# A change to a kernel

A Trainium2 kernel in raw Bass. Each change is traced through the code before it is run; then its result is given, and at the end why.

## The inputs

From the reference program:

~~~python
D_MODEL = 1024
BATCH = 1
SEQ = 256
DEPTH = 2
D_MIX = D_MODEL
GLA_HEADS = 4
GLA_DV = D_MIX // 2 // GLA_HEADS
GLA_DK = GLA_DV // 2
GLA_RANK = 16
GLA_GATE_NORM = 16.0
HG_HEADS = 4
HG_DK = 128
HG_DV = D_MIX // 2 // HG_HEADS
CHUNK = 64
D_FF_DENSE = 2816
N_EXPERTS = 8
TOP_K = 2
D_FF_EXPERT = 3584
PLE_DIM = 256
EPS = 1e-6
HEAD_EPS = 1e-5
F_MIN = 1e-6
GLA_QK = GLA_HEADS * GLA_DK
GLA_V = GLA_HEADS * GLA_DV
HG_K = HG_HEADS * HG_DK
HG_V = HG_HEADS * HG_DV
IN_SPLIT_SIZES = (GLA_QK, GLA_QK, GLA_V, GLA_V, GLA_RANK, GLA_RANK,
                  HG_K, HG_K, HG_K, HG_V, HG_V)
D_IN_PROJ = sum(IN_SPLIT_SIZES)
kernel_name = "hybrid_gla_hgrn2_moe_bidir_encoder"
_drawn_inputs = setup_inputs
def setup_inputs(seed: int = 0) -> dict:
    key = jax.random.key(seed)
    ks = jax.random.split(key, 24)
    f32 = jnp.float32
    def nrm(k, shape, fan_in):
        return jax.random.normal(k, shape, f32) * (fan_in ** -0.5)
    def gain(k, shape):
        return 1.0 + 0.05 * jax.random.normal(k, shape, f32)
    n_dense = (DEPTH + 1) // 2
    n_moe = DEPTH // 2
    return {
        "x": jax.random.normal(ks[0], (BATCH, SEQ, D_MODEL), f32),
        "p": jax.random.normal(ks[1], (DEPTH, BATCH, SEQ, PLE_DIM), f32),
        "w_in": nrm(ks[2], (DEPTH, D_MODEL, D_IN_PROJ), D_MODEL),
        "gla_wg2": nrm(ks[3], (DEPTH, 2, GLA_RANK, GLA_QK), GLA_RANK),
        "gla_bg": 0.1 * jax.random.normal(ks[4], (DEPTH, 2, GLA_QK), f32),
        "hg_lb_logits": jax.random.normal(ks[5], (DEPTH, 2, HG_K), f32),
        "gla_onorm": gain(ks[6], (DEPTH, GLA_DV)),
        "hg_onorm": gain(ks[7], (DEPTH, HG_DV)),
        "w_out": nrm(ks[8], (DEPTH, D_MIX, D_MODEL), D_MIX),
        "norm_mix": gain(ks[9], (DEPTH, D_MODEL)),
        "norm_ffn": gain(ks[10], (DEPTH, D_MODEL)),
        "w_dense_gate": nrm(ks[11], (n_dense, D_MODEL, D_FF_DENSE), D_MODEL),
        "w_dense_up": nrm(ks[12], (n_dense, D_MODEL, D_FF_DENSE), D_MODEL),
        "w_dense_down": nrm(ks[13], (n_dense, D_FF_DENSE, D_MODEL), D_FF_DENSE),
        "w_router": nrm(ks[14], (n_moe, D_MODEL, N_EXPERTS), D_MODEL),
        "w_exp_gate": nrm(ks[15], (n_moe, N_EXPERTS, D_MODEL, D_FF_EXPERT), D_MODEL),
        "w_exp_up": nrm(ks[16], (n_moe, N_EXPERTS, D_MODEL, D_FF_EXPERT), D_MODEL),
        "w_exp_down": nrm(ks[17], (n_moe, N_EXPERTS, D_FF_EXPERT, D_MODEL), D_FF_EXPERT),
        "w_ple_proj": nrm(ks[18], (DEPTH, PLE_DIM, D_MODEL), PLE_DIM),
        "w_ple_gate": nrm(ks[19], (DEPTH, D_MODEL, D_MODEL), D_MODEL),
        "norm_ple": gain(ks[20], (DEPTH, D_MODEL)),
        "norm_final": gain(ks[21], (D_MODEL,)),
    }
def setup_inputs(seed=0):
    import zlib
    import numpy as np
    out = dict(_drawn_inputs(seed))
    spreads = {}
    factors = {}
    for name, (base, spread) in spreads.items():
        noise = np.random.default_rng([zlib.crc32(name.encode()), seed]).standard_normal(out[name].shape)
        drawn = base * np.exp(spread * noise) if base else spread * noise
        out[name] = __import__('jax').numpy.asarray(drawn.astype(out[name].dtype))
    for name, factor in factors.items():
        out[name] = (out[name] * factor).astype(out[name].dtype)
    return out
~~~

## The kernel

This version passes the check below. Parts that the changes do not touch are left out, as marked.

~~~python
from contextlib import ExitStack
import concourse.bass as bass
import numpy as np
from concourse import mybir
F32 = mybir.dt.float32
BF16 = mybir.dt.bfloat16
F32R = mybir.dt.float32r
I32 = mybir.dt.int32
U32 = mybir.dt.uint32
ACT = mybir.ActivationFunctionType
ALU = mybir.AluOpType
P = 128
D = 1024
T = 256
NT = T // P
KD = D // P
DEPTH = 2
EPS, HEAD_EPS, F_MIN = 1e-6, 1e-5, 1e-6
LN_F_MIN = -13.815510557964274
CHUNK = 64
RANK = 16
FF_DENSE, FF_EXPERT, NE, PLE = 2816, 3584, 8, 256
CAP = 128
NJMAX = NE + 3
FG = 256
RING = 6
SLOT = 2048
SPLIT_RING = 3
SUB = 8
SUB_SCALE = 2.0 ** -14
LEVELS = (8, 16, 32)
SPLIT = dict(gq=0, gk=256, gv=512, gr=1024, glr=1536, hq=1568, hff=2080, hfb=2592, hv=3104, hr=3616)
PROJ = [("gr", 0, "tok", "a"), ("gr", 1, "tok", "a"), ("hr", 0, "tok", "a"), ("hr", 1, "tok", "a"),
# ... lines 34 to 40 stand in the diff
O_ID = O_MASK + 7 * P
O_IOTA = O_ID + P
O_TRI = O_IOTA + P
O_ONE = O_TRI + P
O_RST = O_ONE + P
NCONST = O_RST + T
HEADS = [[(u, 64 * hh, 64, 2 * u + hh) for hh in range(2)] for u in range(2)] + \
        [[(u, 0, P, 4 + u - 2)] for u in range(2, 6)]
PAIRS = [[(hd, t) for hd in heads for t in range(NT)] for heads in HEADS]
GROUPS_OF = [2 * len(p) for p in PAIRS]
NGROUP = sum(GROUPS_OF)
GROUP0 = [sum(GROUPS_OF[:u]) for u in range(6)]
def shape_constants(np):
# ... lines 54 to 67 left out
def product_order():
    order = [("rows", "v")]
    for L in range(DEPTH):
# ... lines 71 to 73 left out
        order += [((part, piece, L), engine) for part, piece, _, engine in PROJ]
# ... lines 75 to 85 left out
    for L in range(DEPTH):
# ... lines 87 to 91 left out
def numbered(order, taking):
    taken, place = {"a": 0, "v": 0}, {}
    for name, engine in taking:
        taken[engine] += 1
        place[name] = taken[engine]
    return {name: (n + 1, engine, place[name]) for n, (name, engine) in enumerate(order)}
# ... lines 98 to 100 left out
FIRST_PART = [D // 2, 3 * FG, D // 2, 3 * FG, 3 * FG, D // 2, 3 * FG]
def trunk_kernel(nc, x, p, w_in, gla_wg2, gla_bg, hg_lb_logits, gla_onorm, hg_onorm, w_out, norm_mix,
# ... lines 103 to 105 left out
    with ctx:
# ... lines 107 to 120 left out
        hn = sb("hn", [P, NT, D])
# ... lines 122 to 124 left out
        (W,), (X,) = shared([("W", [P, SPLIT_RING, 2, SLOT], F32R)], [("X", [P, SPLIT_RING, 8, 2, T], F32)])
        assert 8 * 2 * T == 2 * SLOT
        (V, SR, Q, K, G), (SG, HS, HH, HL, VH, VL, YH, YL, PICK, PICKT) = shared(
            [("V", [P, NT, D], F32), ("SR", [P, NT, D], F32), ("Q", [P, 6, T], F32), ("K", [P, 2, 6, T], F32),
             ("G", [P, 2, 6, T], F32)],
# ... lines 130 to 132 left out
        NF = G[:, 0, 0:4, :].rearrange("p a b -> p (a b)")
# ... lines 134 to 136 left out
        LB = sb("LB", [P, 4, 8])
# ... lines 138 to 182 left out
        emptied = {"a": sem("emptied_by_scalar"), "v": sem("emptied_by_vector")}
# ... lines 184 to 196 left out
        forget_ready = sem("forget_ready")
        logf_ready = sem("logf_ready")
        softplus_step = sem("softplus_step")
        sums_ready = sem("sums_ready")
        edge_ready = sem("edge_ready")
        diff_ready = sem("diff_ready")
# ... lines 203 to 244 left out
        ND = FF_DENSE // FG
        NG = FF_EXPERT // FG
        assert ND % 2 == 1 and NG % 2 == 0 and (3 * NG) % RING == 0
        UNITS = []
        for L in range(DEPTH):
            UNITS += [("in", L, part, piece) for part, piece, form, _ in PROJ if form != "decay"]
# ... lines 251 to 266 left out
        def decayed(L, u):
            last = U0[("in", L, "hv", 1)]
            return X2[:, :, :, :] if u % 3 == 2 else X[:, (last - 2 + u % 3) % SPLIT_RING, :, :, :]
        def masked_scores(L, n):
            slot = U0[("in", L, "hv", 1)] % SPLIT_RING
# ... lines 272 to 280 left out
        def _(sp):
# ... lines 282 to 300 left out
            def source(u):
                if u[0] == "in":
                    c = SPLIT[u[2]] + u[3] * FG
                    return col_view(w_in[u[1]])[:, :, c:c + FG]
                if u[0] == "out":
                    return col_view(w_out[u[1]])[:, :, u[2] * FG:(u[2] + 1) * FG]
                if u[0] in ("dg", "du"):
                    w = w_dense_gate if u[0] == "dg" else w_dense_up
                    return col_view(w[0])[:, :, u[1] * FG:(u[1] + 1) * FG]
                if u[0] == "dd":
                    return w_dense_down[0, u[1] * FG:(u[1] + 1) * FG, :].rearrange("(k p) n -> p k n", p=P)
                if u[0] == "pp":
                    return w_ple_proj[u[1]].rearrange("(k p) n -> p k n", p=P)
                return col_view(w_ple_gate[u[1]])[:, :, u[2] * FG:(u[2] + 1) * FG]
# ... lines 315 to 328 left out
            def job_loads(e, j):
                def gate(f, n, i):
                    load(UE + n, gate_v[:, bass.ds(e, 1), :, bass.ds(f * FG, FG)].rearrange("p e k f -> p (e k) f"),
                         3 * NG * j + RING * i)
                def up(f, n, i):
                    load(UE + n, up_v[:, bass.ds(e, 1), :, bass.ds(f * FG, FG)].rearrange("p e k f -> p (e k) f"),
# ... lines 335 to 358 left out
            for t in range(NT):
                sp.wait_ge(out_ready, t + 1)
                sp.dma_start(out[0, t * P:(t + 1) * P, :], hn[:, t, :]).then_inc(out_done, 16)
            sp.wait_ge(out_done, 16 * NT)
        def used(eng, u):
            if u[0] in ("dg", "du"):
                eng.wait_ge(gu_full[u[0] == "du"], u[1] + 1)
            elif u[0] == "dd":
                eng.wait_ge(down_done, u[1] + 1)
            else:
                name = {"in": lambda: (u[2], u[3], u[1]), "out": lambda: ("mix", u[1], u[2]),
                        "pp": lambda: ("pp", u[1], 3), "pg": lambda: ("pg", u[1], u[2])}[u[0]]()
                eng.wait_ge(filled, number[name][0])
        def data(eng, name):
            _, engine, n = number[name]
            eng.wait_ge(emptied[engine], n)
        @block.tensor
        def _(pe):
# ... lines 377 to 392 left out
            def turn_norm(r, first_bank, before=None):
                pe.wait_ge(scale_ready, r + 1)
                for b in range(4):
                    if before is not None:
                        data(pe, before[b])
# ... lines 398 to 403 left out
            def columns(bank, w, count=2, arrival=None):
                for c in range(count):
                    for k in range(KD):
                        if arrival is not None and c == 0 and k % 2 == 0:
                            data(pe, arrival + (k // 2,))
# ... lines 409 to 411 left out
            def tokens(bank, w, act, kt=KD, at=slice(0, FG), arrival=None):
                for t in range(NT):
                    for k in range(kt):
                        if arrival is not None and t == 0 and k % 2 == 0:
                            data(pe, arrival + (k // 2,))
                        last = three(bank[:, t * FG:(t + 1) * FG], parts(act, ALL, k, slice(t * P, (t + 1) * P)),
# ... lines 418 to 421 left out
            def project(L):
# ... lines 423 to 429 left out
                for i, (part, piece, form, _) in enumerate(PROJ):
                    before = held[i] if i < 8 else PROJ[i - 8][:2] + (L,)
                    if before is not None:
                        data(pe, before)
                    bank = psum[PROJ_BANK[part, piece]]
                    if form == "low":
                        last = columns(bank, cols(split(U0[("in", L, part, piece)])), 1)
                    elif form == "decay":
                        data(pe, ("glr", 0, L))
                        pe.wait_ge(wg2_in, 16 * 2 * DEPTH)
                        for u in range(2):
                            last = mm(bank[:, u * T:(u + 1) * T], WG2[:, L, piece, u * P:(u + 1) * P], GLT[:, :],
                                      start=True, stop=True)
                    else:
                        w = cols(split(U0[("in", L, part, piece)]))
                        arrival = ("normT", 3 * L) if i == 0 else None
# ... lines 446 to 452 stand in the diff
                    n = L * NGROUP + g
                    if n >= 4:
                        pe.wait_ge(masked, n - 3)
                    c = 0
                    for keys, k_ap, q_ap in ins:
                        last = mm(psum[4 + n % 4][keys, c * P:(c + 1) * P], k_ap, q_ap, start=True, stop=True)
                        c += keys.stop == P
                    last.then_inc(score_full, 1)
                def weighted(g, sources, head, t, first, final):
                    n = L * NGROUP + g
                    if g % 2:
                        pe.wait_ge(masked, n + 1)
# ... lines 465 to 467 left out
                    for c, s in enumerate(sources):
                        last = mm(o, masked_scores(L, n)[:, c * P:(c + 1) * P], V[:, s, head * P:(head + 1) * P],
# ... lines 470 to 498 left out
            def mix_out(L):
                for b in range(4):
                    pe.wait_ge(y_ready, 3 * L + max(b, 1))
                    transposes(psum[4 + b], lambda kk, t: hn[:, t, (2 * b + kk) * P:(2 * b + kk + 1) * P])
# ... lines 503 to 505 left out
            def dense():
                for n in range(4):
                    data(pe, ("mix", 0, n))
# ... lines 509 to 538 left out
            def route():
                for k in range(KD):
                    if k % 2 == 0:
                        data(pe, ("normT", 4, k // 2))
# ... lines 543 to 547 left out
                data(pe, "logitsT")
# ... lines 549 to 560 left out
            def gather(j):
                pe.wait_ge(hn_ready, 2)
                pe.wait_ge(pick_ready, 2 * j + 2)
                for k in range(KD):
                    for t in range(NT):
                        for part in (NH, NL):
                            last = mm(psum[2 + k // 4][:, (k % 4) * P:(k % 4 + 1) * P],
                                      part[:, t, k * P:(k + 1) * P], PICK[:, t, :],
                                      start=(t == 0 and part is NH), stop=(t == NT - 1 and part is NL))
                    if k % 4 == 3:
                        last.then_inc(gather_full, 1)
            def job(j):
# ... lines 573 to 578 left out
                def gate_or_up(f, half, which, n, on, wait):
# ... lines 580 to 582 left out
                    for k in range(KD):
                        last = three(psum[4 + 2 * half + which][:, 0:FG], parts((VH, VL), ALL, k), parts(w, ALL, k),
# ... lines 585 to 625 left out
                gather(j + 1)
# ... lines 627 to 632 left out
            def ple(L, base, further, jobs=0):
# ... lines 634 to 637 left out
                for n in range(4):
                    tokens(psum[first + n], w, (PH[:, L, :, :], PL[:, L, :, :]), 2,
                           slice(n * FG, (n + 1) * FG)).then_inc(filled, 1)
                turn_norm(3 * L + 2, 4 - first)
                for n in range(4):
                    if n:
                        data(pe, ("normT", 3 * L + 2, n))
                    tokens(psum[4 - first + n], cols(split(base + 1 + n, further)), (XH, XL),
                           arrival=None if n else ("normT", 3 * L + 2)).then_inc(filled, 1)
            for L in range(DEPTH):
                project(L)
                scan(L)
                mix_out(L)
                turn_norm(3 * L + 1, 4, [("yT", L, b) for b in range(4)])
                if L == 0:
                    dense()
# ... lines 654 to 662 stand in the diff
        def both_ways(t, offset, m, step):
            return part_of(t, offset, [[step + m, 2], [2 * m, T // (2 * m)], [1, m]])
        @block.scalar
        def _(act):
            fn = nc.scalar.activation
            def take(name, bank):
                act.wait_ge(filled, number[name][0])
                return psum[bank]
            def high(n, turns=0):
                act.wait_ge(slot_full[n % RING], 16 * (n // RING + 1) + 16 * turns)
                fn(W[:, n % SPLIT_RING, 0, :], ring[:, n % RING, :], ACT.Copy).then_inc(high_ready, 1)
            def follow(u):
                used(act, u)
                high(U0[u] + SPLIT_RING)
            def scaled_high(name, first_bank, column):
                for b in range(4):
                    bank = take(name + (b,), first_bank + b)
                    for c in range(2):
                        col = column(2 * b + c)
                        last = fn(XH[:, 2 * b + c, :], bank[:, c * T:(c + 1) * T], ACT.Copy, scale=RC[:, col:col + 1])
                    last.then_inc(xh_ready, 1)
            def squares_of(r, part):
                c = (0, FIRST_PART[r], D)[part:part + 2]
                for t in range(NT):
                    fn(hn[:, t, c[0]:c[1]], h[:, t, c[0]:c[1]], ACT.Square,
# ... lines 688 to 694 left out
            def norm_last(r):
                fn(WARM[:, 1:2], WARM[:, 0:1], ACT.Sqrt)
# ... lines 697 to 699 left out
                act.wait_ge(mean_ready, r + 1)
                fn(STAT[:, 4, r, :], STAT[:, 3, r, :], ACT.Sqrt).then_inc(root_ready, 1)
            def head_squares(L, bank, unit):
                act.wait_ge(av_done, L * NGROUP + GROUP0[unit] + GROUPS_OF[unit])
                for head in (2 * bank, 2 * bank + 1):
                    for t in range(NT):
                        n = 4 * bank + 2 * t + head % 2
                        fn(hn[:, t, head * P:(head + 1) * P], head_output(head, t), ACT.Square,
                           accum_out=HST[:, 0, n:n + 1]).then_inc(osq, 1)
            def mixer(L):
                last_unit = U0[("in", L, "hv", 1)]
                for part, piece, form, engine in PROJ:
# ... lines 712 to 718 stand in the diff
                            fn(Q[:, 2 + 2 * piece:4 + 2 * piece, :], two, ACT.Silu).then_inc(emptied["a"], 1)
                        else:
                            d, u = (0 if part == "hff" else 1), 2 + 2 * piece
                            fn(G[:, d, u:u + 2, :], two, ACT.Sigmoid)
# ... lines 723 to 737 stand in the diff
                for d, place, c in ((0, 0, 1), (0, 3, 2), (1, 1, 2), (1, 2, 1)):
                    fn(EF[:, d, :, place], TOT[:, d, :, c], ACT.Exp).then_inc(edge_ready, 1)
                for u in range(6):
                    n, xb = L * 6 + u, decayed(L, u)
                    act.wait_ge(diff_ready, 5 * n + 1)
                    fn(xb[:, 1, :, :], xb[:, 0, :, :], ACT.Exp, scale=-1.0).then_inc(exp_ready, 1)
                    fn(xb[:, 0, :, :], xb[:, 0, :, :], ACT.Exp).then_inc(exp_ready, 1)
                    for i, m in enumerate(LEVELS):
                        act.wait_ge(diff_ready, 5 * n + 2 + i)
                        for role in range(2):
                            v = xb[:, 2 + i, role, :]
                            fn(v, v, ACT.Exp, scale=1.0 if role else -1.0).then_inc(exp_ready, 1)
                    fn(xb[:, 5, :, :], G[:, :, u, :], ACT.Exp).then_inc(exp_ready, 1)
                    act.wait_ge(diff_ready, 5 * n + 5)
                    fn(xb[:, 6, :, :], xb[:, 6, :, :], ACT.Exp).then_inc(exp_ready, 1)
# ... lines 753 to 756 left out
                fn(HST[:, 2, 0:12], HST[:, 1, 0:12], ACT.Sqrt).then_inc(oroot, 1)
                act.wait_ge(score_full, L * NGROUP + GROUP0[4])
                high(last_unit + 1)
                act.wait_ge(score_full, L * NGROUP + GROUP0[5])
                high(last_unit + 2)
                head_squares(L, 3, 5)
                act.wait_ge(omean, 2 * L + 2)
                fn(HST[:, 2, 12:16], HST[:, 1, 12:16], ACT.Sqrt).then_inc(oroot, 1)
                scaled_high(("yT", L), 4, lambda k: (C_GON if k < 4 else C_HON) + L)
                high(last_unit + 3)
# ... lines 767 to 771 left out
            def dense():
                first = U0[("dg", 0)]
                def step(f, half, turns, wait):
# ... lines 775 to 778 left out
                    fn(SG[:, half, :], psum[4 + 2 * half][:, :], ACT.Silu).then_inc(silu_ready, 1)
                    if not isinstance(f, int) or f:
                        high(n, turns)
                    else:
                        high(first + 3)
                    act.wait_ge(gu_full[1], f + 1)
                    high(n + 1 if not isinstance(f, int) or f else first + 4, turns)
# ... lines 786 to 788 left out
                    fn(HH[:, half, :], HS[:, half, :], ACT.Copy).then_inc(hh_ready, 1)
                    if not isinstance(f, int) or f:
                        act.wait_ge(down_done, f)
                        high(n + 2, turns)
# ... lines 793 to 801 left out
                high(first + 3 * ND + 2)
            def gather_high(j):
                for b in range(2):
                    act.wait_ge(gather_full, 2 * j + b + 1)
                    for k in range(4 * b, 4 * b + 4):
                        c = C_FFN + KD + k
                        last = fn(VH[:, k, :], psum[2 + b][:, (k % 4) * P:(k % 4 + 1) * P], ACT.Copy,
                                  scale=RC[:, c:c + 1])
                    last.then_inc(vh_ready, 1)
            def job(j):
                base, jt = NG * j, 3 * NG // RING * j
                def silu(f, half, wait):
# ... lines 814 to 816 left out
                    fn(SG[:, half, 0:FG], psum[4 + 2 * half][:, 0:FG], ACT.Silu).then_inc(e_silu, 1)
                def turned(f, half, wait):
# ... lines 819 to 821 left out
                    fn(HH[:, half, 0:FG], psum[2 + half][:, 0:FG], ACT.Copy).then_inc(e_hh, 1)
                def step(f, half, n, turns, wait, turned_wait):
                    silu(f, half, wait)
                    turned(f - 1, 1 - half, turned_wait)
                    high(UE + n, turns)
                    act.wait_ge(e_up, base + f + 1)
                    high(UE + n + 1, turns)
                    act.wait_ge(e_down, base + f)
                    high(UE + n + 2, turns)
                act.wait_ge(pickT_full, j + 1)
                fn(PICKT[:, :], psum[2][:, 0:T], ACT.Copy).then_inc(pickT_ready, 1)
                silu(0, 0, False)
                high(UE + 3, jt)
                act.wait_ge(e_up, base + 1)
                high(UE + 4, jt)
# ... lines 837 to 843 left out
                high(UE + 3 * NG - 1, jt)
                act.wait_ge(e_up, base + NG)
                high(UE + 3 * NG, jt)
                turned(NG - 1, 1, True)
                act.wait_ge(e_down, base + NG - 1)
                high(UE + 3 * NG + 1, jt)
                act.wait_ge(e_down, base + NG)
                for c in range(2):
                    fn(YH[:, c * 512:(c + 1) * 512], psum[c][:, :], ACT.Copy).then_inc(yh_ready, 1)
                gather_high(j + 1)
                high(UE + 3 * NG + 2, jt)
            def ple(L, base, turns):
                act.wait_ge(filled, number[("pp", L, 3)][0])
                high(base + SPLIT_RING, turns)
                scaled_high(("normT", 3 * L + 2), 4 if L else 0, lambda k: C_PLE + KD * L + k)
                for n in range(4):
                    if n == 3:
                        norm_first(3 * L + 3)
                    bank = take(("pg", L, n), (4 if L else 0) + n)
                    if n >= 2:
                        data(act, ("pp", L, n - 2))
                    fn(SG[:, n % 2, :], bank[:, :], ACT.Sigmoid).then_inc(emptied["a"], 1)
                    if n < (1 if L else 3):
                        high(base + SPLIT_RING + 1 + n, turns)
# ... lines 868 to 873 stand in the diff
                    norm_last(3 * L)
# ... lines 875 to 881 stand in the diff
                    for n in range(1, SPLIT_RING):
                        high(n)
                    act.wait_ge(lb_shifted, 1)
                    fn(LBX[:, 3:5, :], LBX[:, 1:3, :], ACT.Exp).then_inc(lb_exp, 1)
                    fn(WRH[:, :, :], WR[:, :, :], ACT.Copy).then_inc(router_high, 1)
                mixer(L)
                scaled_high(("normT", 3 * L + 1), 4, lambda k: C_FFN + KD * L + k)
                if L == 0:
                    dense()
                    further = 0
                else:
                    act.wait_ge(filled, number["logitsT"][0])
                    for t in range(NT):
                        fn(NH[:, t, :], h[:, t, :], ACT.Copy, scale=STAT[:, 2, 4, t:t + 1]).then_inc(nh_ready, 1)
                    act.wait_ge(rt_shift, 1)
                    for t in range(NT):
                        fn(RT[:, 2, t * 8:(t + 1) * 8], RT[:, 1, t * 8:(t + 1) * 8], ACT.Exp,
# ... lines 899 to 911 left out
        def _(pool):
            for L in range(DEPTH):
                for u in range(6):
                    n, xb = L * 6 + u, decayed(L, u)
                    def times(dst, src, other, ready):
                        pool.wait_ge(exp_ready, 10 * n + ready)
                        nc.gpsimd.tensor_tensor(dst, src, other, ALU.mult).then_inc(decayed_ready, 1)
                    for i, m in enumerate(LEVELS):
                        v = both_ways(xb, (2 + i) * 2 * T, m, 0)
                        times(v, v, both_ways(K, u * T, m, 6 * T), 3 + 2 * i)
# ... lines 922 to 924 left out
                    times(xb[:, 6, :, :], xb[:, 6, :, :], K[:, :, u, :], 10)
# ... lines 926 to 936 left out
        def _(dve):
            tt, ts, stt = nc.vector.tensor_tensor, nc.vector.tensor_scalar, nc.vector.scalar_tensor_tensor
# ... lines 939 to 946 left out
            def low(n, further=0):
                dve.wait_ge(high_ready, n + 1 + further)
                s = n % SPLIT_RING
                tt(W[:, s, 1, :], ring[:, n % RING, :], W[:, s, 0, :].bitcast(F32), ALU.subtract).then_inc(split_ready, 1)
            def reciprocal_root(r):
                dve.wait_ge(squares, 4 * r + 4)
                link(tt(STAT[:, 2, r, :], STAT[:, 0, r, :], STAT[:, 1, r, :], ALU.add))
                ts(STAT[:, 3, r, :], STAT[:, 2, r, :], 1.0 / D, EPS, ALU.mult, ALU.add).then_inc(mean_ready, 1)
                dve.wait_ge(root_ready, r + 1)
                link(nc.vector.reciprocal(STAT[:, 2, r, :], STAT[:, 4, r, :]))
                if r < 6:
                    for t in range(NT):
                        last = ts(SCALE[:, t, :], ident, STAT[:, 2, r, t:t + 1], None, ALU.mult)
                    last.then_inc(scale_ready, 1)
            nc.vector.memset(WARM[:, :], 0.0)
            nc.vector.memset(WG2[:, :, :, :], 0.0).then_inc(zeroed, 1)
            nc.vector.memset(ZB[:, :], 0.0)
            nc.vector.memset(JF[:, :], 0.0)
            nc.vector.memset(JC[:, :, :], 0.0)
            link(nc.vector.memset(EF[:, :, :, :], 1.0))
# ... lines 967 to 972 stand in the diff
                    dve.wait_ge(xh_ready, HIGH_BEFORE[name] + b + 1)
                    bank = take(name + (b,), first_bank + b)
                    for c in range(2):
                        col = column(2 * b + c)
                        last = stt(XL[:, 2 * b + c, :], bank[:, c * T:(c + 1) * T], RC[:, col:col + 1],
                                   XH[:, 2 * b + c, :].bitcast(F32), ALU.mult, ALU.subtract)
                    last.then_inc(emptied["v"], 1)
            def bounds_and_router():
                l0, l1 = RC[:, C_LB:C_LB + 8], RC[:, C_LB + 8:C_LB + 16]
                link(tt(LBX[:, 0, :], l0, l1, ALU.max))
                tt(LBX[:, 1, :], l0, LBX[:, 0, :], ALU.subtract)
                tt(LBX[:, 2, :], l1, LBX[:, 0, :], ALU.subtract).then_inc(lb_shifted, 1)
                dve.wait_ge(lb_exp, 1)
                link(tt(LBX[:, 5, :], LBX[:, 3, :], LBX[:, 4, :], ALU.add))
                link(nc.vector.reciprocal(LBX[:, 0, :], LBX[:, 5, :]))
                tt(LBX[:, 1, :], LBX[:, 3, :], LBX[:, 0, :], ALU.mult)
                link(tt(LBX[:, 2, :], LBX[:, 4, :], LBX[:, 0, :], ALU.mult))
                tt(LB[:, 0, :], LBX[:, 1, :], LBX[:, 1, :], ALU.subtract)
                link(tt(LBX[:, 5, :], LBX[:, 1, :], LBX[:, 2, :], ALU.add))
                link(tt(LB[:, 1, :], LBX[:, 5, :], LBX[:, 1, :], ALU.subtract))
                link(ts(LB[:, 2:4, :], LB[:, 0:2, :], -1.0, 1.0, ALU.mult, ALU.add))
                dve.wait_ge(router_high, 1)
                tt(WRL[:, :, :], WR[:, :, :], WRH[:, :, :].bitcast(F32), ALU.subtract).then_inc(router_ready, 1)
            def mixer(L):
                last_unit = U0[("in", L, "hv", 1)]
                g2 = G[:, :, 0:2, :].rearrange("p d u t -> p d (u t)")
                soft = hn[:, 0, :].rearrange("p (d n) -> p d n", d=2)
                def chunk_sums(units):
                    for u in units:
                        nc.vector.tensor_tensor_scan(G[:, 0, u, :], reset, G[:, 0, u, :], 0.0, ALU.mult, ALU.add)
                        back = part_of(G, (6 + u) * T + T - 1, [[-1, T]])
                        last = nc.vector.tensor_tensor_scan(back, reset, back, 0.0, ALU.mult, ALU.add)
                    return last
                def difference(u, part):
                    n, xb = L * 6 + u, decayed(L, u)
# ... lines 1008 to 1013 stand in the diff
                           ALU.subtract).then_inc(diff_ready, 1)
                    if part < 3:
                        m = LEVELS[part]
                        for role, first, step in ((0, 0, 6 * T), (1, 6 * T, -6 * T)):
                            last = tt(both_ways(xb, (2 + part) * 2 * T + role * T, m, 0),
                                      both_ways(G, first + u * T, m, step),
                                      part_of(G, first + u * T + m - 1 + role,
                                              [[step + (1, -1)[role], 2], [2 * m, T // (2 * m)], [0, m]]),
                                      ALU.subtract)
                        last.then_inc(diff_ready, 1)
                    else:
                        tt(part_of(xb, 6 * 2 * T, [[T, 2], [CHUNK, 4], [1, CHUNK]]),
                           part_of(TOT, u * 4, [[24, 2], [1, 4], [0, CHUNK]]),
                           part_of(G, u * T, [[6 * T, 2], [CHUNK, 4], [1, CHUNK]]),
                           ALU.subtract).then_inc(diff_ready, 1)
                def diagonal(u):
                    n, xb = L * 6 + u, decayed(L, u)
                    dve.wait_ge(exp_ready, 10 * n + 2)
                    stt(xb[:, 0, :, :], xb[:, 0, :, :], SUB_SCALE, part_of(Q, u * T, [[0, 2], [1, T]]),
                        ALU.mult, ALU.mult).then_inc(diag_ready, 1)
                    stt(xb[:, 1, :, :], xb[:, 1, :, :], SUB_SCALE, K[:, :, u, :],
                        ALU.mult, ALU.mult).then_inc(diag_ready, 1)
                for part, piece, form, engine in PROJ:
                    if engine == "v":
                        bank = take((part, piece, L), PROJ_BANK[part, piece])
                        two = bank[:, :].rearrange("p (a n) -> p a n", a=2)
                    if part == "glr":
                        nc.vector.tensor_copy(GLT[:, :], bank[0:2 * RANK, 0:T]).then_inc(emptied["v"], 1)
                    elif part == "gq":
                        ts(Q[:, 0:2, :], two, float(P // 2) ** -0.5, None, ALU.mult).then_inc(emptied["v"], 1)
                    elif part == "gk":
                        nc.vector.tensor_copy(K[:, 0, 0:2, :], two)
                        nc.vector.tensor_copy(K[:, 1, 0:2, :], two).then_inc(emptied["v"], 1)
                    elif part == "z":
                        for u in range(2):
# ... lines 1049 to 1074 stand in the diff
                        link(stt(g2, g2, 0.0, soft, ALU.min, ALU.subtract))
                        link(ts(g2, g2, 1.0 / 16.0, LN_F_MIN, ALU.mult, ALU.max))
                        link(chunk_sums(range(2)))
                        nc.vector.tensor_copy(TOT[:, 0, :, :], G[:, 0, :, CHUNK - 1:T:CHUNK])
                        nc.vector.tensor_copy(TOT[:, 1, :, :], G[:, 1, :, 0:T:CHUNK]).then_inc(sums_ready, 1)
                        dve.wait_ge(sums_ready, L + 1)
                    if (part, piece) == ("gv", 1):
                        for i in range(4):
# ... lines 1083 to 1088 stand in the diff
                    dve.wait_ge(osq, 16 * L + b)
                    ts(HST[:, 1, a:b], HST[:, 0, a:b], 1.0 / P, HEAD_EPS, ALU.mult, ALU.add).then_inc(omean, 1)
                def gated(bank):
                    for head in (2 * bank, 2 * bank + 1):
                        for t in range(NT):
                            n, c = 4 * bank + 2 * t + head % 2, head * P
                            last = stt(hn[:, t, c:c + P], head_output(head, t), HST[:, 3, n:n + 1],
                                       SR[:, t, c:c + P], ALU.mult, ALU.mult)
                    return last
                def mask(g):
                    n = L * NGROUP + g
                    if g == 0:
                        dve.wait_ge(masks_in, 16)
# ... lines 1102 to 1105 left out
                    tt(masked_scores(L, n)[:, 0:w], psum[4 + n % 4][:, 0:w], CST[:, O_MASK + (g % 2) * 512:][:, 0:w],
                       ALU.mult).then_inc(masked, 1)
                def add_up(g):
# ... lines 1109 to 1111 left out
                    tt(a[:, 0:256], a[:, 0:256], a[:, 256:512], ALU.add).then_inc(summed, 1)
# ... lines 1113 to 1129 left out
                low(last_unit + 1)
# ... lines 1131 to 1133 left out
                low(last_unit + 2)
                scaled_low(("yT", L), 4, lambda k: (C_GON if k < 4 else C_HON) + L)
                low(last_unit + 3)
                for n in range(4):
                    two = take(("mix", L, n), n)[:, :].rearrange("p (a n) -> p a n", a=2)
                    hv = h[:, :, n * FG:(n + 1) * FG]
                    tt(hv, two, hv, ALU.add).then_inc(emptied["v"], 1)
                    if n > 1:
                        data(dve, ("mix", L, n))
                        nc.vector.memset(LBX[:, 0, 0:1], 0.0).then_inc((h_first, h_ready)[n - 2], 1)
                    if n < 3:
                        low(U0[("out", L, n)] + SPLIT_RING)
                reciprocal_root(3 * L + 1)
                low(U0[("out", L, 3)] + SPLIT_RING)
            def dense():
                first = U0[("dg", 0)]
                def step(f, half, further):
                    static = isinstance(f, int)
                    n = first + 3 * (f if static else 2 - half) + 2
                    if static and f == 0:
                        low(first + 3)
                    else:
                        low(n, further)
                    dve.wait_ge(silu_ready, f + 1)
                    dve.wait_ge(gu_full[1], f + 1)
                    tt(HS[:, half, :], psum[5 + 2 * half][:, :], SG[:, half, :], ALU.mult).then_inc(hs_ready, 1)
                    low(first + 4 if static and f == 0 else n + 1, further)
                    dve.wait_ge(hh_ready, f + 1)
                    tt(HL[:, half, :], HS[:, half, :], HH[:, half, :].bitcast(F32), ALU.subtract).then_inc(hidden_ready, 1)
                    if not (static and f == 0):
                        low(n + 2, further)
# ... lines 1165 to 1171 left out
                for c in range(2):
                    for t in range(NT):
                        hv = h[:, t, c * 512:(c + 1) * 512]
                        last = tt(hv, psum[2 * t + c][:, :], hv, ALU.add)
                    last.then_inc((h_first, h_ready)[c], 1)
                reciprocal_root(2)
                low(first + 3 * ND + 2)
            def route():
# ... lines 1180 to 1183 left out
                nc.vector.tensor_copy(GLT[0:NE, :], take("logitsT", 4)[0:NE, 0:T]).then_inc(emptied["v"], 1)
                nc.vector.tensor_copy(RT[:, 0, :], take("logits", 4)[:, 0:16]).then_inc(emptied["v"], 1)
                data(dve, "logits")
# ... lines 1187 to 1191 left out
                link(tt(both(4), both(2), wide(RT[:, 3, 2:4].unsqueeze(2)), ALU.mult))
# ... lines 1193 to 1200 left out
                tt(picks, RT[:, 9, :], RT[:, 10, :], ALU.add).then_inc(rt_mask, 1)
                first, second = both(6, 1), both(6, 2)[:, :, 1:2]
                link(tt(RT[:, 3, 4:6].unsqueeze(2), first, second, ALU.add))
                link(nc.vector.reciprocal(RT[:, 3, 6:8], RT[:, 3, 4:6]))
                link(tt(both(11), both(6), wide(RT[:, 3, 6:8].unsqueeze(2)), ALU.mult))
                tt(both(12), both(9), wide(both(11, 1)), ALU.mult)
                link(tt(both(15), both(10), wide(both(11, 2)[:, :, 1:2]), ALU.mult))
                link(tt(gates, RT[:, 12, :], RT[:, 15, :], ALU.add))
                for t in range(NT):
                    dve.wait_ge(nh_ready, t + 1)
                    stt(NL[:, t, :], h[:, t, :], STAT[:, 2, 4, t:t + 1], NH[:, t, :].bitcast(F32),
                        ALU.mult, ALU.subtract).then_inc(hn_ready, 1)
                bank = take("rank", 5)
                nc.vector.tensor_copy(RT[:, 14, 0:8], bank[:, 16:24])
                link(stt(RT[:, 15, :], bank[:, 0:16], 1.0, picks, ALU.add, ALU.mult))
                nc.vector.memset(LBX[:, 0, 0:1], 0.0).then_inc(emptied["v"], 1)
                place = RT[:, 16, :]
                link(ts(place, RT[:, 15, :], -1.0, None, ALU.add))
# ... lines 1219 to 1222 left out
            def further_jobs():
                gates, place = RT[:, 13, :], RT[:, 16, :]
                over, upto, rank = RT[:, 17, 0:8], RT[:, 18, 0:8], RT[:, 19, 0:8]
                link(ts(over, RT[:, 14, 0:8], CAP + 0.5, None, ALU.is_gt))
                link(nc.vector.tensor_tensor_scan(upto, ones[:, 0:8], over, 0.0, ALU.mult, ALU.add))
# ... lines 1228 to 1230 left out
                for e in range(NJMAX - NE):
                    sel, scr = RT[:, 20, 0:8], RT[:, 21, 0:8]
                    link(stt(sel, rank, float(e), over, ALU.is_equal, ALU.mult))
                    link(stt(scr, sel, 1.0, iota8, ALU.mult, ALU.mult, accum_out=JF[:, NE + e:NE + e + 1]))
                    for t in range(NT):
                        w = slice(8 * t, 8 * t + 8)
                        link(stt(scr, sel, 1.0, place[:, w], ALU.mult, ALU.mult, accum_out=RT[:, 22, t:t + 1]))
                        link(stt(scr, sel, 1.0, gates[:, w], ALU.mult, ALU.mult, accum_out=JC[:, NE + e, 2 + t:3 + t]))
                    link(ts(JC[:, NE + e, 0:2], RT[:, 22, 0:2], -float(CAP), None, ALU.add))
# ... lines 1240 to 1242 left out
            def picks(j):
# ... lines 1244 to 1246 left out
                for t in range(NT):
                    ts(PICK[:, t, :], iota, PLACE[:, t:t + 1], None, ALU.is_equal).then_inc(pick_ready, 1)
            def gather_low(j):
                for b in range(2):
                    dve.wait_ge(vh_ready, 2 * j + b + 1)
                    for k in range(4 * b, 4 * b + 4):
                        c = C_FFN + KD + k
                        last = stt(VL[:, k, :], psum[2 + b][:, (k % 4) * P:(k % 4 + 1) * P], RC[:, c:c + 1],
                                   VH[:, k, :].bitcast(F32), ALU.mult, ALU.subtract)
                    last.then_inc(gathered, 1)
            def job(j):
# ... lines 1258 to 1261 left out
                def hidden(f, half, wait):
# ... lines 1263 to 1266 left out
                    tt(HS[:, half, 0:FG], psum[5 + 2 * half][:, 0:FG], SG[:, half, 0:FG], ALU.mult).then_inc(e_hid, 1)
                def turned(f, half):
                    dve.wait_ge(e_hh, base + f + 1)
                    tt(HL[:, half, 0:FG], psum[2 + half][:, 0:FG], HH[:, half, 0:FG].bitcast(F32),
                       ALU.subtract).then_inc(e_ht, 1)
                def step(f, half, n, on, wait):
                    turned(f - 1, 1 - half)
                    low(UE + n, on)
                    hidden(f, half, wait)
                    low(UE + n + 1, on)
                    low(UE + n + 2, on)
                low(UE + 3, further)
                hidden(0, 0, False)
                low(UE + 4, further)
# ... lines 1281 to 1286 left out
                low(UE + 3 * NG - 1, further)
                hidden(NG - 1, 1, True)
                low(UE + 3 * NG, further)
                turned(NG - 1, 1)
                picks(j + 1)
                low(UE + 3 * NG + 1, further)
# ... lines 1293 to 1299 left out
                for t in range(NT):
                    for c in range(2):
                        dve.wait_ge(scat_full, 4 * j + 2 * t + c + 1)
                        hv = h[:, t, c * 512:(c + 1) * 512]
                        stt(hv, psum[4 + 2 * t + c][:, :], GATE[:, t:t + 1], hv,
                            ALU.mult, ALU.add).then_inc(scat_done, 1)
                low(UE + 3 * NG + 2, further)
            def ple(L, base, further):
                low(base + SPLIT_RING, further)
                scaled_low(("normT", 3 * L + 2), 4 if L else 0, lambda k: C_PLE + KD * L + k)
                for n in range(4):
                    bank = take(("pp", L, n), (0 if L else 4) + n)
                    data(dve, ("pg", L, n))
                    tt(HS[:, n % 2, :], bank[:, :], SG[:, n % 2, :], ALU.mult).then_inc(emptied["v"], 1)
                    data(dve, ("pp", L, n))
                    hv = h[:, :, n * FG:(n + 1) * FG]
                    last = tt(hv, hv, HS[:, n % 2, :].rearrange("p (a n) -> p a n", a=2), ALU.add)
                    if n > 1:
                        last.then_inc((h_first, h_ready)[n - 2], 1)
                    if n < (1 if L else 3):
                        low(base + SPLIT_RING + 1 + n, further)
            for L in range(DEPTH):
                if L:
                    reciprocal_root(3 * L)
# ... lines 1324 to 1330 stand in the diff
                        tt(PL[:, layer, :, :], two, PH[:, layer, :, :].bitcast(F32),
                           ALU.subtract).then_inc(emptied["v"], 1)
                    for n in range(1, SPLIT_RING):
                        low(n)
                    bounds_and_router()
                mixer(L)
                scaled_low(("normT", 3 * L + 1), 4, lambda k: C_FFN + KD * L + k)
                if L == 0:
                    dense()
                    ple(0, U0[("pp", 0)], 0)
                else:
                    route()
# ... lines 1343 to 1355 left out
            for t in range(NT):
                stt(hn[:, t, :], h[:, t, :], STAT[:, 2, 6, t:t + 1], NF[:, :], ALU.mult, ALU.mult).then_inc(out_ready, 1)
# ... lines 1358 to 1379 left out
~~~

## The check

Each version is built for the chip and then run in the instruction-level simulator with its race detector on. The run must end, and the outputs must be finite and agree with the reference within bounds. A version can fail by a data race, a semaphore race, a deadlock, NaN or inf, wrong values, a read of memory that it has not written, or a refusal by the build. The simulator fills memory that was never written with NaN and refuses most reads of bytes that still belong to an earlier tile.

## Change 1, to the kernel above

~~~diff
--- before.py
+++ after.py
@@ -34,7 +34,7 @@
         ("hq", 0, "col", "a"), ("hq", 1, "col", "a"), ("hff", 0, "col", "a"), ("hff", 1, "col", "a"),
         ("hfb", 0, "col", "a"), ("hfb", 1, "col", "a"), ("glr", 0, "low", "v"), ("gq", 0, "col", "v"),
         ("gk", 0, "col", "v"), ("z", 0, "decay", "v"), ("z", 1, "decay", "v"), ("gv", 0, "tok", "v"),
-        ("gv", 1, "tok", "v"), ("hv", 0, "tok", "v"), ("hv", 1, "tok", "v")]
+        ("gv", 1, "tok", "a"), ("hv", 0, "tok", "a"), ("hv", 1, "tok", "v")]
 PROJ_BANK = {(s[0], s[1]): (4 + n) % 8 for n, s in enumerate(PROJ)}
 C_MIX, C_FFN, C_PLE, C_BG, C_LB, C_GON, C_HON, NROW = 0, 16, 32, 48, 56, 72, 74, 76
 O_MASK = 0
@@ -446,7 +446,7 @@
                         last = columns(bank, w) if form == "col" else tokens(bank, w, (XH, XL), arrival=arrival)
                     last.then_inc(filled, 1)
             def scan(L):
-                data(pe, ("hfb", 1, L))
+                data(pe, ("hv", 0, L))
                 data(pe, ("hv", 1, L))
                 waiting = []
                 def scores(g, ins):
@@ -654,9 +654,9 @@
                     ple(0, U0[("pp", 0)], 0)
                 else:
                     route()
+                    gather(0)
                     pe.wait_ge(table_ready, 1)
                     nj = NE + nc.tensor.value_load(JT[0:1, 15:16], min_val=0, max_val=NJMAX - NE)
-                    gather(0)
                     with pe.Fori(0, nj) as j:
                         job(j)
                     ple(1, UE, 3 * NG * nj, nj)
@@ -712,7 +712,10 @@
                     if engine == "a":
                         bank = take((part, piece, L), PROJ_BANK[part, piece])
                         two = bank[:, :].rearrange("p (a n) -> p a n", a=2)
-                        if form == "tok":
+                        if part in ("gv", "hv"):
+                            c = (0 if part == "gv" else 512) + piece * FG
+                            fn(V[:, :, c:c + FG], two, ACT.Copy).then_inc(emptied["a"], 1)
+                        elif form == "tok":
                             c = piece * FG + (512 if part == "hr" else 0)
                             fn(SR[:, :, c:c + FG], two, ACT.Silu).then_inc(emptied["a"], 1)
                         elif part == "hq":
@@ -723,15 +726,16 @@
                             fn(K[:, d, u:u + 2, :], two, ACT.Sigmoid, scale=-1.0).then_inc(emptied["a"], 1)
                     if form != "decay" and U0[("in", L, part, piece)] + SPLIT_RING <= last_unit:
                         follow(("in", L, part, piece))
-                    if part == "gk":
-                        act.wait_ge(forget_ready, L + 1)
+                    if part == "gq":
+                        act.wait_ge(forget_ready, 2 * L + 2)
                         fn(G[:, :, 2:6, :], G[:, :, 2:6, :], ACT.Ln).then_inc(logf_ready, 1)
+                    soft = hn[:, 0, :].rearrange("p (d u t) -> p d u t", d=2, u=2)
                     if (part, piece) == ("z", 1):
                         data(act, ("z", 1, L))
-                        soft = hn[:, 0, :].rearrange("p (d u t) -> p d u t", d=2, u=2)
                         fn(soft, G[:, :, 0:2, :], ACT.Abs).then_inc(softplus_step, 1)
                         act.wait_ge(softplus_step, 3 * L + 1)
                         fn(soft, soft, ACT.Exp, scale=-1.0).then_inc(softplus_step, 1)
+                    if (part, piece) == ("gv", 0):
                         act.wait_ge(softplus_step, 3 * L + 2)
                         fn(soft, soft, ACT.Ln, bias=1.0).then_inc(softplus_step, 1)
                 act.wait_ge(sums_ready, L + 1)
@@ -868,6 +872,7 @@
             act.wait_ge(zeroed, 1)
             norm_first(0)
             norm_last(0)
+            high(0)
             data(act, "rows")
             for L in range(DEPTH):
                 if L:
@@ -875,7 +880,6 @@
                     follow(("pg", 0, 3))
                 scaled_high(("normT", 3 * L), 0, lambda k: C_MIX + KD * L + k)
                 if L == 0:
-                    high(0)
                     for layer in range(DEPTH):
                         fn(PH[:, layer, :, :], take(("pT", layer), 5 + layer)[:, :].rearrange("p (a n) -> p a n", a=2),
                            ACT.Copy).then_inc(xh_ready, 1)
@@ -967,6 +971,7 @@
             dve.wait_ge(small_in, 16 * NSMALL)
             reciprocal_root(0)
             nc.vector.tensor_copy(RC[:, :], take("rows", 7)[:, 0:NROW]).then_inc(emptied["v"], 1)
+            low(0)
             data(dve, "rows")
             def scaled_low(name, first_bank, column):
                 for b in range(4):
@@ -1008,6 +1013,8 @@
                     if part == 0:
                         if u >= 3:
                             dve.wait_ge(score_full, L * NGROUP + GROUP0[u - 2])
+                        elif u < 2:
+                            used(dve, ("in", L, *(("gv", 1), ("hv", 0))[u]))
                         tt(part_of(xb, 0, [[T, 2], [SUB, T // SUB], [1, SUB]]),
                            part_of(G, u * T, [[6 * T, 2], [SUB, T // SUB], [1, SUB]]),
                            part_of(G, u * T + SUB // 2 - 1, [[6 * T, 2], [SUB, T // SUB], [0, SUB]]),
@@ -1049,26 +1056,27 @@
                             c = C_BG + 4 * L + 2 * piece + u
                             last = ts(G[:, piece, u, :], bank[:, u * T:(u + 1) * T], RC[:, c:c + 1], None, ALU.add)
                         last.then_inc(emptied["v"], 1)
-                    elif part in ("gv", "hv"):
+                    elif part in ("gv", "hv") and engine == "v":
                         c = (0 if part == "gv" else 512) + piece * FG
                         nc.vector.tensor_copy(V[:, :, c:c + FG], two).then_inc(emptied["v"], 1)
                     if form != "decay" and U0[("in", L, part, piece)] + SPLIT_RING <= last_unit:
                         low(U0[("in", L, part, piece)] + SPLIT_RING)
-                    if part == "gq":
+                    if (part, piece) == ("hff", 0):
                         data(dve, ("hq", 1, L))
                         ts(Q[:, 2:6, :], Q[:, 2:6, :], float(P) ** -0.5, None, ALU.mult)
-                        data(dve, ("hfb", 1, L))
-                        for d in range(2):
-                            for u in range(4):
-                                c = 4 * d + u
-                                ts(K[:, d, 2 + u, :], K[:, d, 2 + u, :], LB[:, 2 + L, c:c + 1], None, ALU.mult)
-                                last = ts(G[:, d, 2 + u, :], G[:, d, 2 + u, :], LB[:, 2 + L, c:c + 1],
-                                          LB[:, L, c:c + 1], ALU.mult, ALU.add)
+                    if (part, piece) in (("hfb", 0), ("glr", 0)):
+                        d = 0 if part == "hfb" else 1
+                        data(dve, (("hff", "hfb")[d], 1, L))
+                        for u in range(4):
+                            c = 4 * d + u
+                            ts(K[:, d, 2 + u, :], K[:, d, 2 + u, :], LB[:, 2 + L, c:c + 1], None, ALU.mult)
+                            last = ts(G[:, d, 2 + u, :], G[:, d, 2 + u, :], LB[:, 2 + L, c:c + 1],
+                                      LB[:, L, c:c + 1], ALU.mult, ALU.add)
                         link(last)
-                        ts(G[:, :, 2:6, :], G[:, :, 2:6, :], F_MIN, None, ALU.max).then_inc(forget_ready, 1)
-                    if (part, piece) == ("z", 1):
+                        ts(G[:, d, 2:6, :], G[:, d, 2:6, :], F_MIN, None, ALU.max).then_inc(forget_ready, 1)
+                    if (part, piece) in (("gk", 0), ("z", 0)):
                         dve.wait_ge(logf_ready, L + 1)
-                        chunk_sums(range(2, 6))
+                        chunk_sums(range(2, 4) if part == "gk" else range(4, 6))
                     if (part, piece) == ("gv", 0):
                         dve.wait_ge(softplus_step, 3 * L + 3)
                         data(dve, ("z", 1, L))
@@ -1083,6 +1091,7 @@
                             difference(0, i)
                     elif (part, piece) == ("hv", 0):
                         diagonal(0)
+                    elif (part, piece) == ("hv", 1):
                         for i in range(4):
                             difference(1, i)
                 def head_means(a, b):
@@ -1324,7 +1333,6 @@
                     low(U0[("pg", 0, 3)] + SPLIT_RING)
                 scaled_low(("normT", 3 * L), 0, lambda k: C_MIX + KD * L + k)
                 if L == 0:
-                    low(0)
                     for layer in range(DEPTH):
                         dve.wait_ge(xh_ready, HIGH_BEFORE[("pT", layer)] + 1)
                         two = take(("pT", layer), 5 + layer)[:, :].rearrange("p (a n) -> p a n", a=2)
~~~

### Trace

**Step 1. Hunks in order.**
- `PROJ`: `("gv",1)` and `("hv",0)` go from "v" to "a". Banks `(4+n)%8` stay: gv1 (n=16) 4, hv0 (n=17) 5, hv1 (n=18) 6.
- `scan`: the PE wait `("hfb",1,L)` becomes `("hv",0,L)`.
- PE layer 1: `gather(0)` moves ahead of `table_ready` and `value_load`; banks 2 and 3.
- Scalar mixer: a new `V` copy branch; `Ln` of `G[:, :, 2:6]` moves from gk to gq with `forget_ready` 2L+2; the softplus `Ln` moves from z1 to gv0.
- Scalar and vector start: `high(0)` and `low(0)` move earlier.
- `difference`: a `used` wait for u<2.
- Vector mixer: Q scaling at hff0; forget work split by direction at hfb0 and glr; scans split over gk and z0; `difference(1, i)` moves to hv1.

**Step 2. Numbering.** `order` carries the engine from `PROJ`, and `numbered` counts each name on its engine. ACT walks `PROJ` in order and increments `emptied["a"]` once in the new branch. DVE skips both pieces through `engine == "v"`, so neither engine increments twice. The construction of `taking` is left out; the printed mixer loops agree with `PROJ` order.

**Step 3. Are banks and `V` protected for the scan?** Group n=0 writes bank 4, n=1 bank 5, n=2 bank 6, n=3 bank 7. ACT reads banks 4 and 5. `data(pe, ("hv", 0, L))` covers gv1 too, being earlier on the same ACT count. `data(pe, ("hv", 1, L))` covers bank 6 and, earlier on DVE, gq in bank 7, gk in 0, z in 1 and 2, gv0 in 3. The dropped hfb1 wait is a lower ACT count. The same two waits order all four `V` quarters before `weighted` reads them.

**Step 4. Is the ACT copy legal and well placed?** `two` is [128,2,256] fp32 in PSUM; `V[:, :, c:c+FG]` is [128,2,256] in SBUF. c is 256 for gv1 and 512 for hv0; hv1 uses 768 and gv0 uses 0. All columns are covered. The branch precedes `form == "tok"`, so no Silu is applied and `SR` is untouched. ACT reads PSUM and writes SBUF, which the Trainium skill's page on PSUM permits. In layer 1, `V` shares bytes with buffers such as `SG` and `HS` of layer 0. ACT reaches gv1 only after DVE finished the PLE additions to `h`, since the norm of layer 1 needs `h_ready`.

**Step 5. Overwriting weights with X.** `decayed(L,0)` uses the slot of unit last-2, that is gv1; u=1 uses that of hv0. DVE formerly knew PE was done by taking those banks, a wait now gone. The replacement `used(dve, ("in", L, *(("gv", 1), ("hv", 0))[u]))` resolves to `filled` for `("gv",1,L)` and `("hv",0,L)`. It stands before the first write of `xb` in part 0, and parts 1 to 3 follow in DVE order. That is the lost edge, restored. For u=2 no wait existed or is added; its difference still follows the hv1 take.

**Step 6. Forget gate in layer 0.** Units with offsets: hff0 6, hff1 7, hfb0 8, hfb1 9, glr 10, gq 11, gk 12, gv0 13, gv1 14, hv0 15, hv1 16. At hff0, DVE does `low(9)`, then waits for hq1 and scales Q; both Q pieces have landed. At hfb0 it does `low(11)`, waits for hff1, and changes only d=0, while ACT may write d=1 for hfb: disjoint bytes. At glr it waits for hfb1 and changes d=1. Each direction has `link(last)` before the clamp, and each clamp increments `forget_ready`: 1, 2, then 3, 4 in layer 1. ACT waits for 2 and 4 before `Ln` over both directions. `LB` was finished in `bounds_and_router` with a link, before the mixer.

**Step 7. Can ACT at gq and DVE at glr block one another?** ACT at gq first runs `follow`, giving `high(14)`, then waits for `forget_ready`. DVE at glr needs filled glr and `high(13)`, which ACT gave at glr. PE fills gq with unit 11, lowered at hfb0. DVE therefore reaches the second increment without anything ACT does after its wait. At gk, DVE needs `high(15)`, then `logf_ready`; ACT issues `Ln` before it comes to gk. No cycle. The scans take units 2,3 at gk and 4,5 at z0, both after `logf_ready` L+1; `range(4,6)` completes the set before `TOT` is read, with later links between.

**Step 8. Softplus.** Abs gives 3L+1, Exp 3L+2. At gv0 ACT does `high(16)` after filled gv0, waits for 3L+2 (its own increment), and runs `Ln` for 3L+3. DVE at gv0 does `low(16)`, which needs that `high(16)`, then waits for 3L+3. The order of both sides matches. `soft` is assigned in every iteration, so the name exists at gv0.

**Step 9. The tail: does `diagonal(0)` hold up hv1?** DVE at gv1 waits for filled gv1 and gives `diff_ready` 2 in part 0, then 3, 4, 5. At hv0 `diagonal(0)` waits for `exp_ready` 2. ACT gets there after taking gv1 and hv0 and after `sums_ready`, given at gv0. PE fills hv0 into bank 5 after hfb1 was emptied, with `low(15)` done at gk. Nothing ACT needs comes from hv1. DVE then takes hv1, copies, and calls `difference(1, i)`, giving 6 to 10; ACT's u=1 wait for 6 is met. In layer 1 every count shifts by 30 for `diff_ready` and 60 for `exp_ready`.

**Step 10. Start.** ACT `norm_last(0)` needs `mean_ready`, given inside DVE's `reciprocal_root(0)`; then `high(0)` waits only for ring slot 0. DVE `low(0)` waits for `high_ready` 1 after copying `RC` and incrementing, so ACT's "rows" wait does not depend on it. Unit 0 remains first in both sequences, keeping the `high_ready` and `split_ready` counts. SP's first loads are left out; no printed line makes unit 0 wait for rows.

**Step 11. `gather(0)` early.** It waits for `hn_ready` 2 and `pick_ready` 2, which cover NH, NL and PICK. Banks 2 and 3 last held `mix` pieces, which DVE emptied before the norm that feeds routing. It signals `gather_full` as before, once per bank, and `job` still follows the count load. The DVE order of the table and first picks is left out; neither printed producer waits for PE to pass `table_ready`.

**Step 12. Weighing.** No printed line gives a fault. The riskiest new access is the DVE write of `xb` for u=0 over the gv1 weights, closed by the new `used` wait; next is the scan's reuse of banks 4 and 5, closed by `data(pe, ("hv", 0, L))`. Residual doubt lies in `taking`, SP's opening loads and the table code. The forecast is a pass.

Verdict before the run: it passes the check (chance of passing: 86 in 100).

### Result

The version passed the check.

## Why change 1 passed

A near version failed with a data race:

~~~text
RaceCondition: Single-core race (core 0)
WRITE(X) without proper synchronization with prior op READ(W) which is PE instruction #704, but this WRITE is only synchronized with PE instructions through #677.
Prior Instruction I-1207 :  PE Matmult out=[dt.float32@bank4_set+256:[[512, 128], [1, 256]]] in=[dt.float32r@W_set+8192:[[12288, 128], [1, 256]], dt.float32r@XL_set+128:[[2048, 128], [1, 128]]] start_tensor_calc=False stop_tensor_calc=False tile_size=(128, 128) tile_position=(0, 0) 
[cut]
~~~

From that version to this one:

~~~diff
--- before.py
+++ after.py
@@ -1014,4 +1014,6 @@
                         if u >= 3:
                             dve.wait_ge(score_full, L * NGROUP + GROUP0[u - 2])
+                        elif u < 2:
+                            used(dve, ("in", L, *(("gv", 1), ("hv", 0))[u]))
                         tt(part_of(xb, 0, [[T, 2], [SUB, T // SUB], [1, SUB]]),
                            part_of(G, u * T, [[6 * T, 2], [SUB, T // SUB], [1, SUB]]),
~~~

The change moves the bank copies of `("gv",1)` and `("hv",0)` from the vector engine to the scalar engine. `decayed(L, u)` then places the X buffers of u=0 and u=1 in the split slots of exactly those two weight pieces. Before the change, the vector engine's own `take` of each piece proved that the tensor engine had finished reading the weights. Afterwards it skips both takes. The added line `used(dve, ("in", L, *(("gv", 1), ("hv", 0))[u]))` waits on `filled` before the first `tt` into `xb`, and so restores the order at u=0.

The near version lacks only that `elif` branch and raced. Its message names a write of X against a matmul reading `W_set+8192` into `bank4_set+256`. A slot holds 4096 elements, so 8192 is slot 2. Unit 14, `("gv",1)`, has 14 % 3 = 2 and bank (4+16) % 8 = 4, and offset 256 is t=1. The write was ordered only through PE instruction #677, while the read was #704. The message leaves the writer unnamed; it is likely the u=0 `difference`. At u=1 the added wait is redundant: `difference(1, i)` now follows the vector engine's `take` of `("hv",1)`, whose `filled` count comes after that of `("hv",0)`.

The rule comes from the code's aliasing of W and X and from the message: a write over weights needs a wait that covers their last matmul.

The trace in hindsight. The forecast was right. Step 5 decided it: it saw that the takes had been the protection and that the `used` wait replaces them before part 0. Step 5 overstates one point: at u=1 no edge was lost, since the `take` of `("hv",1)` before `difference(1, i)` already covers the matmuls of `("hv",0)`; only u=0 needed the new wait. The recount agrees for units 14 and 15, banks 4 and 5, `diff_ready` 6 to 10 for u=1, and shifts of 30 and 60 in layer 1. Step 2 rested on the left-out `taking`, step 10 on SP's opening loads, and step 11 on the table and first picks. The pass settles these doubts for the simulated run, including the earlier `gather(0)` and `high(0)`; it proves nothing about the chip.

To carry over. When a PSUM read moves to another engine, list what the old engine's wait also protected, above all later writes by that engine over the matmul's operands, and check that a wait that covers the same matmul precedes the first such write.
